# A change to a kernel

A Trainium2 kernel in Tile. Each change is traced through the code before it is run; then its result is given, and at the end why.

## The inputs

From the reference program:

~~~python
D_MODEL = 1024
BATCH = 1
SEQ = 1024
DEPTH = 1
ATTN_HEAD_DIM = 64
ATTN_HEADS = D_MODEL // ATTN_HEAD_DIM
ATTN_KV_HEADS = ATTN_HEADS // 4
ATTN_GROUP = ATTN_HEADS // ATTN_KV_HEADS
WINDOW = 128
MLSTM_HEADS = 8
MLSTM_V_DIM = D_MODEL // MLSTM_HEADS
MLSTM_QK_DIM = MLSTM_V_DIM // 2
MLSTM_CHUNK = 64
CONV_WIDTH = 4
GATE_SOFTCAP = 15.0
D_FF = ((8 * D_MODEL // 3 + 127) // 128) * 128
FFN_RESIDUAL_WEIGHT = 0.5
NORM_EPS = 1e-6
SZ_AQ = ATTN_HEADS * ATTN_HEAD_DIM
SZ_AK = ATTN_KV_HEADS * ATTN_HEAD_DIM
SZ_AV = ATTN_KV_HEADS * ATTN_HEAD_DIM
SZ_MQ = MLSTM_HEADS * MLSTM_QK_DIM
SZ_MK = MLSTM_HEADS * MLSTM_QK_DIM
SZ_MV = MLSTM_HEADS * MLSTM_V_DIM
SZ_MO = MLSTM_HEADS * MLSTM_V_DIM
SZ_MI = MLSTM_HEADS
SZ_MF = MLSTM_HEADS
SZ_GATES = 2 * D_MODEL
F_OFFSET = SPLIT_POINTS[7]
IN_WIDTH = SPLIT_POINTS[8] + SZ_GATES
kernel_name = "hybrid_swa_mlstm_macaron_block"
_drawn_inputs = setup_inputs
def setup_inputs(seed: int = 0) -> dict:
    key = jax.random.key(seed)
    ks = jax.random.split(key, 24)
    f32 = jnp.float32
    def dense(k, fan_in, fan_out):
        return jax.random.normal(k, (DEPTH, fan_in, fan_out), f32) * fan_in ** -0.5
    def gain(k, shape):
        return 1.0 + 0.05 * jax.random.normal(k, shape, f32)
    b_in = 0.02 * jax.random.normal(ks[7], (DEPTH, IN_WIDTH), f32)
    f_bias = jnp.linspace(3.0, 6.0, MLSTM_HEADS, dtype=f32)
    b_in = b_in.at[:, F_OFFSET:F_OFFSET + SZ_MF].add(f_bias)
    return {
        "x": jax.random.normal(ks[0], (BATCH, SEQ, D_MODEL), f32),
        "ffn1_norm": gain(ks[1], (DEPTH, D_MODEL)),
        "ffn1_w_gate": dense(ks[2], D_MODEL, D_FF),
        "ffn1_w_up": dense(ks[3], D_MODEL, D_FF),
        "ffn1_w_down": dense(ks[4], D_FF, D_MODEL),
        "mix_norm": gain(ks[5], (DEPTH, D_MODEL)),
        "w_in": dense(ks[6], D_MODEL, IN_WIDTH),
        "b_in": b_in,
        "attn_sinks": 0.5 * jax.random.normal(ks[8], (DEPTH, ATTN_HEADS), f32),
        "mlstm_conv": jax.random.normal(ks[9], (DEPTH, CONV_WIDTH, SZ_MQ + SZ_MK), f32) * CONV_WIDTH ** -0.5,
        "mlstm_head_norm": gain(ks[10], (DEPTH, MLSTM_HEADS, MLSTM_V_DIM)),
        "w_proj_attn": dense(ks[11], SZ_AQ, D_MODEL),
        "w_proj_mlstm": dense(ks[12], SZ_MV, D_MODEL),
        "w_out": dense(ks[13], D_MODEL, D_MODEL),
        "ffn2_norm": gain(ks[14], (DEPTH, D_MODEL)),
        "ffn2_w_gate": dense(ks[15], D_MODEL, D_FF),
        "ffn2_w_up": dense(ks[16], D_MODEL, D_FF),
        "ffn2_w_down": dense(ks[17], D_FF, D_MODEL),
        "final_norm": gain(ks[18], (D_MODEL,)),
    }
def setup_inputs(seed=0):
    import zlib
    import numpy as np
    out = dict(_drawn_inputs(seed))
    spreads = {}
    factors = {'attn_sinks': 23.659, 'mlstm_head_norm': 4.208, 'ffn2_norm': 3.009}
    for name, (base, spread) in spreads.items():
        noise = np.random.default_rng([zlib.crc32(name.encode()), seed]).standard_normal(out[name].shape)
        drawn = base * np.exp(spread * noise) if base else spread * noise
        out[name] = __import__('jax').numpy.asarray(drawn.astype(out[name].dtype))
    for name, factor in factors.items():
        out[name] = (out[name] * factor).astype(out[name].dtype)
    return out
~~~

## The kernel

This version passes the check below. Parts that the changes do not touch are left out, as marked.

~~~python
from contextlib import ExitStack
import numpy as np
import concourse.bacc as bacc
import concourse.bass as bass
import concourse.tile as tile
from concourse import mybir
from concourse._compat import with_exitstack
from concourse.bass_utils import run_bass_kernel_spmd
F32 = mybir.dt.float32
R32 = mybir.dt.float32r
AF = mybir.ActivationFunctionType
OP = mybir.AluOpType
AX = mybir.AxisListType
PSUM = bass.MemoryType.PSUM
D = 1024
KT = D // 128
# ... lines 17 to 26 stand in the diff
AV_K = (slice(0, 3), slice(3, 6), slice(6, 8))
ATT_US = 1.4
BUB = 2
# ... lines 30 to 36 stand in the diff
T_AQ, T_AK, T_MQ, T_MK, T_MO, T_G = 0, 8, 10, 14, 18, 26
class Weights:
    def __init__(self, nc, pool):
        self.nc, self.pool = nc, pool
        self.plan, self.raw, self.parts = [], {}, {}
        self.loaded = self.split = self.whole = self.next = 0
        self.on_pool = False
    def load_to(self, n):
        while self.loaded < min(n, len(self.plan)):
            key, src = self.plan[self.loaded]
            a, b = src.shape[1:]
            raw = self.pool.tile([128, UNIT], F32, name="wraw", bufs=2)
            v = raw[:, :a * b].rearrange("p (a b) -> p a b", b=b)
            self.nc.sync.dma_start(v, src)
            self.raw[self.loaded] = v
            self.loaded += 1
    def hi_to(self, n):
        n = min(n, len(self.plan))
        self.load_to(n)
        while self.split < n:
            v = self.raw.pop(self.split)
            a, b = v.shape[1:]
            hi = self.pool.tile([128, UNIT], R32, name="whi", bufs=4)
            hv = hi[:, :a * b].rearrange("p (a b) -> p a b", b=b)
            self.nc.scalar.activation(hv, v, AF.Copy)
            self.parts[self.split] = (hv, v)
            self.split += 1
    def split_to(self, n):
        n = min(n, len(self.plan))
        self.hi_to(n)
        while self.whole < n:
            hv, v = self.parts[self.whole]
            a, b = v.shape[1:]
            lo = self.pool.tile([128, UNIT], R32, name="wlo", bufs=4)
            lv = lo[:, :a * b].rearrange("p (a b) -> p a b", b=b)
            (self.nc.gpsimd if self.on_pool else self.nc.vector).tensor_sub(lv, v, hv.bitcast(F32))
            self.parts[self.whole] = (hv, lv)
            self.whole += 1
# ... lines 75 to 102 stand in the diff
        self.next += 1
        self.split_to(i + ahead)
        self.hi_to(i + 1 + ahead)
        return self.parts.pop(i)
@with_exitstack
def layer(ctx, tc, I, out):
    nc = tc.nc
    ctx.enter_context(tc.manual_schedule())
    consts = ctx.enter_context(tc.tile_pool(name="consts", bufs=1))
    slots = ctx.enter_context(tc.tile_pool(name="slots", bufs=1))
    wpool = ctx.enter_context(tc.tile_pool(name="wpool", bufs=1))
# ... lines 114 to 129 stand in the diff
        for k in range(2):
            W.plan.append((("mv", t, k), I["wmv"][t, k]))
    def plan_mix():
        for k in range(3):
            W.plan.append((("av", k), I["wav"][:, AV_K[k]]))
# ... lines 135 to 141 left out
        for d in range(KT):
            W.plan.append((("pa", d), I["wpa"][d]))
# ... lines 144 to 150 left out
            if t < 2:
                plan_tile(T_MQ + t + 2), plan_tile(T_MK + t + 2), plan_mv(t + 2)
        for w in ("pm", "wo"):
            for d in range(KT):
                W.plan.append(((w, d), I["w" + w][d]))
    plan_ffn(1)
    plan_mix()
    plan_mix()
    plan_ffn(2)
    def const(name, shape, dt=F32):
        return consts.tile(shape, dt, name=name)
    gains = const("gains", [128, 4, KT])
    nc.scalar.dma_start(gains, I["gains"])
    mean = const("mean", [128, 2])
    nc.vector.memset(mean, 1.0 / D)
    mhalf = const("mhalf", [128, 8])
# ... lines 167 to 172 left out
    xd = dram.tile([2, 128, KT, HS], F32, name="xd")
    late = {}
    def late_consts(pool):
        t = pool.tile([128, HS], F32, name="nsq", bufs=nbufs(pool))
        j0, j1 = t[:, :256], t[:, 256:]
        nc.gpsimd.iota(j0, pattern=[[1, 256]], base=0, channel_multiplier=-1, allow_small_or_imprecise_dtypes=True)
        def cc(name, shape, dt=F32):
            return const(name, [128] + shape, dt)
        binf = cc("binf", [NF])
        nc.scalar.dma_start(binf, I["binf"])
        bav = cc("bav", [272])
        nc.scalar.dma_start(bav, bass.AP(tensor=I["bav"].tensor, offset=I["bav"].offset, ap=[[0, 128], [1, 272]]))
        sink = cc("sink", [16])
        nc.scalar.dma_start(sink, bass.AP(tensor=I["sinks"].tensor, offset=I["sinks"].offset, ap=[[0, 128], [1, 16]]))
        conv = cc("conv", [8, 4])
        nc.scalar.dma_start(conv, I["conv"])
        hgain = cc("hgain", [8])
        nc.scalar.dma_start(hgain, I["hgain"])
        bhalf = cc("bhalf", [NF])
        nc.vector.tensor_scalar(bhalf, binf, 0.5, None, op0=OP.mult)
        identr = cc("identr", [128], R32)
        amask = cc("amask", [2, 256])
        lmask = cc("lmask", [128], R32)
        selr = cc("selr", [8], R32)
        self_ = cc("self", [8])
        nc.vector.tensor_copy(identr, ident)
        nc.vector.tensor_scalar(lmask, j0[:, :128], 0.0, NEG, op0=OP.is_lt, op1=OP.mult)
        nc.vector.tensor_scalar(j1, j0, 0.0, None, op0=OP.is_gt)
        nc.vector.scalar_tensor_tensor(j1, j0, 128.0, j1, op0=OP.is_le, op1=OP.mult)
        nc.vector.tensor_scalar(amask[:, 0], j1, -1.0, -NEG, op0=OP.add, op1=OP.mult)
# ... lines 203 to 208 left out
        psel = cc("psel", [4, 2, 64], R32)
# ... lines 210 to 213 left out
        nc.vector.tensor_reduce(gmask, ident[:, :32].rearrange("p (c h) -> p c h", c=4), axis=AX.X, op=OP.add)
        nc.vector.tensor_add(gsel, ident[:, 0:8], ident[:, 8:16])
        for q in range(2, 4):
            nc.vector.tensor_add(gsel, gsel, ident[:, 8 * q:8 * q + 8])
        nc.vector.tensor_copy(gselT, ident[:, None, 0:8].to_broadcast([128, 4, 8]))
        kh = dram.tile([128, 4, 2, 128], F32, name="kh")
# ... lines 220 to 226 stand in the diff
    def pump():
        for g in list(bg):
            try:
                next(g)
            except StopIteration:
                bg.remove(g)
    def drain():
        while bg:
            pump()
    def stats(pool, acc, x, first, eng=nc.vector):
        sq = pool.tile([128, HS], F32, name="nsq", bufs=nbufs(pool))[:, :x.shape[-1]]
        nc.scalar.activation(acc if first else sq, x, AF.Square)
        if not first:
            eng.tensor_add(acc, acc, sq)
    def rstd_of(pool, psum, acc, n=4):
        ps = psum.tile([128, n, 2], F32, name="mm")
        for b in range(n):
            for j, a in enumerate(acc):
                nc.tensor.matmul(ps[:, b], a[:, 128 * b:128 * b + 128], mean, start=j == 0, stop=j == len(acc) - 1)
        v = pool.tile([128, 4], F32, name="nv", bufs=1)[:, :n]
        nc.vector.tensor_scalar(v, ps[:, :, 0], EPS, None, op0=OP.add)
        nc.gpsimd.tensor_tensor(v, v, mhalf[:, :n], op=OP.pow)
        yield
        yield
# ... lines 251 to 257 stand in the diff
        for _ in range(wait):
            yield
        for r in rstd_of(pool, psum, [acc]):
# ... lines 261 to 273 stand in the diff
        for _ in range(3):
            yield
        for r in rstd_of(pool, psum, [acc]):
            yield
        prev = None
        for k in range(KT + 1):
            if k < KT:
                t = pool.tile([128, HS], F32, name="nsq", bufs=nbufs(pool))
                nc.vector.scalar_tensor_tensor(t, xs(k), gains[:, which, k:k + 1], r, op0=OP.mult, op1=OP.mult)
                nc.scalar.activation(H[:, k, 0], t, AF.Copy)
            if prev is not None:
                nc.gpsimd.tensor_sub(H[:, k - 1, 1], prev, H[:, k - 1, 0].bitcast(F32))
            prev = t
            yield
    def slot(i, shape, dt=R32):
        return slots.tile([128] + shape, dt, name=f"s{i}")
    def mm3(ps, hi, lo, xh, xl, first, last):
# ... lines 291 to 443 stand in the diff
        late[n] for n in ("binf", "bav", "sink", "conv", "hgain", "bhalf", "identr", "amask", "lmask", "selr", "psel",
                          "gmask", "gsel", "gselT", "kh", "vh"))
    c2 = ExitStack()
    pool = c2.enter_context(tc.tile_pool(name="mix", bufs=1, reuse_waits="tile"))
    psum = c2.enter_context(tc.tile_pool(name="psm", bufs=3, space=PSUM, reuse_waits="tile"))
    def mc(name, shape, dt=F32):
        return pool.tile([128] + shape, dt, name=name)
# ... lines 451 to 453 left out
    C = mc("C", [4, 2, 130])
    nc.gpsimd.memset(C, 0.0)
    GR = mc("GR", [HS], R32)
# ... lines 457 to 461 left out
    def gemm(key, src, ev):
        hi, lo = W.get(key)
        ps = psum.tile([128, HS], F32, name="mm")
        for k in range(KT):
            mm3(ps, hi[:, k], lo[:, k], src[:, k, 0], src[:, k, 1], k == 0, k == KT - 1)
            if k == 3:
                W.mid()
            if k in (1, 3, 5):
                yield 1.3
        later = ev(ps)
        yield 1.3
        if later:
            deferred.append(later)
    deferred = []
    def mix(hf, sH, sO, sQ, H, m0):
        queue = []
        state = {"cur": None, "debt": 0.0}
        def step():
            if state["cur"] is None:
                if not queue:
                    return None
                key, g = queue.pop(0)
                state["cur"] = (key, g)
            try:
                t = next(state["cur"][1])
                while t and deferred:
                    deferred.pop(0)()
                pump()
                return t
            except StopIteration:
                done.add(state["cur"][0])
                state["cur"] = None
                return 0.0
        done = set()
        def fill(us):
            state["debt"] += us
            while state["debt"] > 0:
                t = step()
                if t is None:
# ... lines 501 to 503 left out
        def ensure(*keys):
            for key in keys:
# ... lines 506 to 509 left out
        def add(key, g):
# ... lines 511 to 541 left out
        def av_task():
            parts = [W.get(("av", k), ahead=2 if k < 2 else 1) for k in range(3)]
            pb = {}
            for b in range(4):
                ks = [(b, k) for k in range(KT)]
                if b == 0:
                    ks = [(c, k) for q in AV_K for c in range(2) for k in range(q.start, q.stop)]
                if b == 1:
                    ks = []
                for c, k in ks:
                    if k == 0:
                        pb[c] = psum.tile([128, 272], F32, name="mm")
                    ps = pb[c]
                    hi, lo = parts[k // 3]
                    hi, lo = hi[:, k % 3], lo[:, k % 3]
# ... lines 557 to 570 left out
        def mv_task(t, V):
# ... lines 572 to 574 left out
            parts = [W.get(("mv", t, k)) for k in range(2)]
            nc.gpsimd.memset(V[:, :, :, 128:], 1.0)
            for b in range(4):
                ps = psum.tile([128, 256], F32, name="mm")
                for k in range(KT):
                    hi, lo = parts[k // 4]
                    hi, lo = hi[:, k % 4], lo[:, k % 4]
# ... lines 582 to 589 left out
        def ev_conv(kind, t, dst):
# ... lines 591 to 593 left out
            def ev(ps):
# ... lines 595 to 601 left out
                def later():
                    th = z[:, :HS]
# ... lines 604 to 607 left out
        def gating(xp):
# ... lines 609 to 615 left out
            ti, tf, u, s, s2, L, a, M, wi, wk, cum, em, nM, t0 = (row(i) for i in range(14))
# ... lines 617 to 688 left out
        def attn_rounds(xp, ap, blocks, gate, Ob):
            st = {}
            def scores(i):
# ... lines 692 to 694 left out
                for j in range(4):
                    q = QS[:, s, j, 128 * n:128 * n + 128]
                    nc.tensor.matmul(ps[:, j], q, K[:, s, 0, 128 * n:128 * n + 256], start=j % 2 == 0, stop=False,
                                     skip_group_check=True)
                    nc.tensor.matmul(ps[:, j], q, K[:, s, 1, 128 * n:128 * n + 256], start=False, stop=j % 2 == 1,
                                     skip_group_check=True)
# ... lines 701 to 720 left out
            def scale(i):
# ... lines 722 to 772 left out
            for i in range(N + 4):
                def at(k, *fs):
# ... lines 775 to 838 left out
        def lm_state(xp, lp, t):
# ... lines 840 to 846 left out
            sq = lp.tile([128, HS], F32, name="hr", bufs=1)[:, :128]
            for c in range(4):
                first = hf == 0 and c == 0
                last = hf == 1 and c == 3
# ... lines 851 to 857 left out
                for h in range(2):
                    nc.tensor.matmul(pn[:, h], Wt[:, h, c], V[:, c, h], start=first and h == 0, stop=h == 1,
                                     skip_group_check=True)
# ... lines 861 to 874 left out
            dn = y[:, :, :, 128]
# ... lines 876 to 962 left out
        with ExitStack() as cl:
            xp = cl.enter_context(tc.tile_pool(name=f"psl{hf}", bufs=5, space=PSUM, reuse_waits="tile"))
            lp = cl.enter_context(tc.tile_pool(name=f"lst{hf}", bufs=1, reuse_waits="tile"))
# ... lines 966 to 971 left out
            def run(*gens):
                gens = list(gens)
                while gens:
                    for g in list(gens):
                        try:
                            next(g)
# ... lines 978 to 980 left out
            def add_mo(t):
                for hd in (2 * t, 2 * t + 1):
                    add(("mo", hd), gemm(("in", T_MO + hd), H,
# ... lines 984 to 987 left out
            for t in range(4):
                if t < 3:
                    add_mo(t + 1)
                for j in G1_FILL[t]:
                    add(("g1", j), gemm(("in", T_G + 8 + j), H,
                                        lambda ps, j=j: ev_tanh(T_G + 8 + j, mg[0][:, 8 + j])(ps)))
                gens = [lm_state(xp, lp, t)]
                if t < 3:
                    gens.append(lm_weights(xp, lp, t + 1))
                run(*gens)
            ensure(*[("g1", j) for j in range(8)])
        MG = slot(sH, [KT, 2, HS])
        def ev_pm(d):
            def ev(ps):
                t = mg[0][:, 8 + d]
                nc.vector.scalar_tensor_tensor(t, t, 1.0, ps, op0=OP.add, op1=OP.mult)
                nc.vector.scalar_tensor_tensor(t, t, 0.5, m0[:, d], op0=OP.mult, op1=OP.add)
                nc.scalar.activation(MG[:, d, 0], t, AF.Copy)
                nc.vector.tensor_sub(MG[:, d, 1], t, MG[:, d, 0].bitcast(F32))
            return ev
        for d in range(KT):
            add(("pm", d), gemm(("pm", d), HM, ev_pm(d)))
# ... lines 1010 to 1012 left out
    with ExitStack() as c3:
        op = c3.enter_context(tc.tile_pool(name="res", bufs=1, reuse_waits="tile"))
        two.append(op)
        xb = pool.tile([128, KT, HS], F32, name="m0", bufs=1)
        for k in range(KT):
            nc.sync.dma_start(xb[:, k], xd[1, :, k])
        Hcur = slot(1, [KT, 2, HS])
        bg.append(norm(op, psum, lambda k: xb[:, k], 1, Hcur))
        xr = {}
        def xload(d):
            if d < KT:
                xr[d] = op.tile([128, HS], F32, name="xr", bufs=2)
                nc.sync.dma_start(xr[d], xd[0, :, d])
        def ev_res(d):
            def ev(ps):
                nc.vector.scalar_tensor_tensor(xr[d], ps, 0.5, xr[d], op0=OP.mult, op1=OP.add)
                nc.sync.dma_start(xd[0, :, d], xr[d])
            return ev
        xload(0)
        for d in range(KT):
            xload(d + 1)
            for _ in gemm(("wo", d), MG, ev_res(d)):
                pump()
        drain()
    m0 = pool.tile([128, KT, HS], F32, name="m0", bufs=1)
    MG = mix(1, 1, 0, 2, Hcur, m0)
# ... lines 1039 to 1071 stand in the diff
        for _ in range(0 if p == end else 2):
# ... lines 1073 to 1096 stand in the diff
            stats(pool, fa[h][:, own], x, d == 0)
            fa[p] = [fa[h][:, own]]
        if h == 1:
# ... lines 1100 to 1106 stand in the diff
    r = {}
    r["x"] = c(i["x"][0].T.reshape(KT, 128, 2, HS).transpose(2, 1, 0, 3))
    for n in (1, 2):
        g = i[f"ffn{n}_w_gate"][0].reshape(KT, 128, FT, 128)
        u = i[f"ffn{n}_w_up"][0].reshape(KT, 128, FT, 128)
        r[f"gu{n}"] = c(np.stack([g, u], 0).transpose(3, 2, 0, 1, 4))
        r[f"dn{n}"] = c(i[f"ffn{n}_w_down"][0].reshape(FT, 128, KT, 128).transpose(2, 1, 0, 3))
    def per_part(v):
        return c(v.reshape(-1, 128).T)
    r["gains"] = c(np.stack([per_part(v) for v in (i["ffn1_norm"][0], i["mix_norm"][0], i["ffn2_norm"][0],
                                                   i["final_norm"])], 1))
    w, b = i["w_in"][0], i["b_in"][0]
    at = np.cumsum([0, 1024, 256, 256, 512, 512, 1024, 1024, 8, 8, 2048])
    part = {n: slice(at[j], at[j + 1]) for j, n in enumerate(("aq", "ak", "av", "mq", "mk", "mv", "mo", "mi", "mf", "g"))}
    heads = [(2 * p + s) * 4 + j for p in range(2) for j in range(4) for s in range(2)]
    perm = np.concatenate([np.arange(64) + 64 * h for h in heads])
    fcols = np.concatenate([at[0] + perm] + [np.arange(part[n].start, part[n].stop) for n in ("ak", "mq", "mk", "mo", "g")])
    r["win"] = c(w[:, fcols].reshape(KT, 128, NF, 128).transpose(2, 1, 0, 3))
    r["binf"] = per_part(b[fcols])
    tcols = np.concatenate([np.arange(part[n].start, part[n].stop) for n in ("av", "mi", "mf")])
    r["wav"] = c(w[:, tcols].reshape(KT, 128, 272).transpose(1, 0, 2))
    r["bav"] = c(b[tcols])
    r["wmv"] = c(w[:, part["mv"]].reshape(2, 4, 128, 4, 256).transpose(3, 0, 2, 1, 4))
    r["bmv"] = c(b[part["mv"]])
# ... lines 1131 to 1136 left out
def kernel(**inputs):
    arrays = _lay_out({n: np.asarray(v) for n, v in inputs.items()})
    nc = bacc.Bacc("TRN2", target_bir_lowering=False, num_devices=1)
    I = {n: nc.dram_tensor(n, a.shape, mybir.dt.from_np(a.dtype), kind="ExternalInput").ap() for n, a in arrays.items()}
    out = nc.dram_tensor("out_0_dram", (2, 128, KT, HS), F32, kind="ExternalOutput").ap()
    with tile.TileContext(nc) as tc:
        layer(tc, I, out)
    r = run_bass_kernel_spmd(nc, [arrays], core_ids=[0])
    y = np.asarray(r.results[0]["out_0_dram"])
    return np.ascontiguousarray(y.transpose(2, 1, 0, 3).reshape(D, S).T.reshape(1, S, D))
~~~

## The check

Each version is built for the chip and then run in the instruction-level simulator with its race detector on. The run must end, and the outputs must be finite and agree with the reference within bounds. A version can fail by a data race, a semaphore race, a deadlock, NaN or inf, wrong values, a read of memory that it has not written, or a refusal by the build. The simulator fills memory that was never written with NaN and refuses most reads of bytes that still belong to an earlier tile. Tile gives a tile its slot at its first write; tiles of one tag take their slots in the order in which the code first writes them, while other ready work may be reordered; a deadlock over slots is found when the kernel is built. The race detector takes semaphore waits and drains, with what follows from them, as order. Queue order serves between TensorE's matmuls and transposes, except in the row-tile case below; on another engine it does not order a compute instruction's write after an earlier compute instruction's read, whatever the distance. It also counts as data races, when nothing orders them, two engines on one PSUM bank and 32-partition quadrant, reads included; two matmuls from different row tiles of one tiling mode into one bank and quadrant; and two Pool instructions in which different Q7 cores both read or both write the same 16 partitions, the cores being counted from each operand's start partition. A wait on an engine's compute instruction covers its earlier compute instructions. Most reads of SBUF or PSUM bytes last written under another tensor's name are refused, padding included.

## Change 1, to the kernel above

~~~diff
--- before.py
+++ after.py
@@ -17,10 +17,13 @@
 S = 1024
 HS = S // 2
 FT = 2816 // 128
-GROUPS = (6, 6, 5, 5)
+CHUNK = 4
 HALVES = ((0, HS), (HS, HS))
 QUARTERS = ((HS, HS // 2), (HS + HS // 2, HS // 2))
 UNIT = D
+CHUNKS = [(0, FT % CHUNK)] + [(f, CHUNK) for f in range(FT % CHUNK, FT, CHUNK)]
+RING = 24
+PRODUCTS = (1, 2, 6, 7, 4, 5, 3)
 EPS = 1e-6
 NEG = -1e30
 NF = 42
@@ -30,7 +33,7 @@
 GATE_US = 3.9
 GATE_N = 4
 WARM = 3
-SHIFT = 3
+SHIFT = 12
 LM_US = 2.0
 G1_FILL = (range(0, 1), range(1, 3), range(3, 5), range(5, 8))
 ATT_FILL = (range(0, 4), range(4, 8))
@@ -75,28 +78,6 @@
             self.load_to(self.whole + 2)
     def mid(self):
         self.split_to(self.split)
-    def start(self, n, between):
-        tiles = []
-        for key, src in self.plan[:n]:
-            raw = self.pool.tile([128, UNIT], F32, name="wraw", bufs=2)
-            hi = self.pool.tile([128, UNIT], R32, name="whi", bufs=4)
-            lo = self.pool.tile([128, UNIT], R32, name="wlo", bufs=4)
-            a, b = src.shape[1:]
-            tiles.append([t.rearrange("p (a b) -> p a b", b=b) for t in (raw, hi, lo)] + [src, a // 2])
-        for part in range(2):
-            for raw, hi, lo, src, m in tiles:
-                s = slice(m * part, m * part + m)
-                self.nc.sync.dma_start(raw[:, s], src[:, s])
-            between[part]()
-        for part in range(2):
-            for raw, hi, lo, src, m in tiles:
-                s = slice(m * part, m * part + m)
-                self.nc.scalar.activation(hi[:, s], raw[:, s], AF.Copy)
-                self.nc.vector.tensor_sub(lo[:, s], raw[:, s], hi[:, s].bitcast(F32))
-            between[2 + part]()
-        for i, (raw, hi, lo, src, m) in enumerate(tiles):
-            self.parts[i] = (hi, lo)
-        self.loaded = self.split = self.whole = n
     def get(self, key, ahead=2):
         i = self.next
         assert self.plan[i][0] == key, (self.plan[i][0], key)
@@ -114,16 +95,9 @@
     dram = ctx.enter_context(tc.tile_pool(name="dram", bufs=1, space=bass.MemoryType.DRAM))
     W = Weights(nc, wpool)
     def plan_ffn(n):
-        gu, dn = I[f"gu{n}"], I[f"dn{n}"]
-        f0 = 0
-        for g, G in enumerate(GROUPS):
-            for f in range(f0, f0 + G):
-                for w in range(2):
-                    W.plan.append(((n, "gu", f, w), gu[f, :, w]))
-            for r in range(2 if g == len(GROUPS) - 1 else 1):
-                for d in range(KT):
-                    W.plan.append(((n, "dn", g, d), dn[d, :, f0:f0 + G]))
-            f0 += G
+        for c, (f0, G) in enumerate(CHUNKS):
+            for d in [d for _ in range(2 if c == len(CHUNKS) - 1 else 1) for d in range(0, KT, 2)]:
+                W.plan.append(((n, "dn", f0, d), I[f"dn{n}"][d:d + 2, :, f0:f0 + G].rearrange("d p f c -> p d (f c)")))
     def plan_tile(t):
         W.plan.append((("in", t), I["win"][t]))
     def plan_mv(t):
@@ -220,7 +194,9 @@
         vh = dram.tile([128, 4, 128], F32, name="vh")
         late.update(locals())
     def nbufs(p):
-        return 2 if p in two else 4
+        return RING if p in wide else 2 if p in two else 4
+    def temp(p, dt=F32):
+        return p.tile([128, HS], dt, name="nsq", bufs=nbufs(p))
     two = []
     wide = []
     bg = []
@@ -251,7 +227,7 @@
         ps = psum.tile([128, 128 * n], F32, name="mm")
         for b in range(n):
             nc.tensor.transpose(ps[:, 128 * b:128 * b + 128], v[:, b:b + 1].to_broadcast([128, 128]), ident)
-        r = pool.tile([128, HS], F32, name="nr", bufs=2 if pool in wide else 1)[:, :128 * n]
+        r = (temp(pool) if pool in wide else pool.tile([128, HS], F32, name="nr", bufs=1))[:, :128 * n]
         nc.scalar.activation(r, ps, AF.Copy)
         yield r
     def rstd_task(pool, psum, acc, dst, wait):
@@ -261,13 +237,9 @@
             if r is not None:
                 dst.append(r)
             yield
-    def gained(x, which, k, H):
-        g = gains[:, which, k:k + 1]
-        nc.scalar.activation(H[:, k, 0], x, AF.Copy, scale=g)
-        nc.vector.scalar_tensor_tensor(H[:, k, 1], x, g, H[:, k, 0].bitcast(F32), op0=OP.mult, op1=OP.subtract)
     def norm(pool, psum, xs, which, H, acc=None, eng=nc.vector):
         if acc is None:
-            acc = pool.tile([128, HS], F32, name="nacc", bufs=nbufs(pool) // 2)
+            acc = temp(pool) if pool in wide else pool.tile([128, HS], F32, name="nacc", bufs=nbufs(pool) // 2)
             for k in range(KT):
                 stats(pool, acc, xs(k), k == 0, eng)
                 yield
@@ -291,153 +263,291 @@
         nc.tensor.matmul(ps, hi, xh, start=first, stop=False)
         nc.tensor.matmul(ps, hi, xl, start=False, stop=False)
         nc.tensor.matmul(ps, lo, xh, start=False, stop=last)
-    def ffn(n, pool, psum, X, H, R, done):
-        gs0 = 0
-        pend = []
-        def evac(f, w, h, ps, o, t):
-            def go():
-                if w == 0:
-                    nc.vector.tensor_mul(t, ps, R[h])
-                    nc.scalar.activation(ps, t, AF.Tanh, scale=0.5)
-                    nc.vector.scalar_tensor_tensor(t, ps, 1.0, t, op0=OP.add, op1=OP.mult)
+    def operands():
+        t = [slot(i, [KT, 2, HS]) for i in range(3)]
+        own = {}
+        def of(p):
+            if p == 3:
+                return lambda k, i: own[k][i]
+            i, k0 = {1: (0, 0), 2: (0, 4), 6: (1, 0), 7: (1, 4), 4: (2, 0), 5: (2, 4)}[p]
+            return lambda k, i_=None: t[i][:, k0 + k, i_]
+        return {p: of(p) for p in PRODUCTS}, own
+    def parted(x, hi, lo):
+        nc.scalar.activation(hi, x, AF.Copy)
+        nc.vector.tensor_sub(lo, x, hi.bitcast(F32))
+    def mixed(pool, Xn, op, own):
+        for k in range(4):
+            own[k] = [temp(pool, R32) for _ in range(2)]
+            t = temp(pool)
+            nc.gpsimd.tensor_sub(t, Xn[4 + k][1], Xn[k][1])
+            parted(Xn[4 + k][1], *own[k])
+            nc.gpsimd.tensor_sub(Xn[k][1], Xn[k][1], Xn[k][0])
+            nc.gpsimd.tensor_add(Xn[k][0], Xn[k][0], t)
+            nc.gpsimd.tensor_sub(Xn[4 + k][0], Xn[4 + k][0], Xn[k][0])
+            parted(Xn[k][0], op[6](k, 0), op[6](k, 1))
+            yield
+            parted(t, op[7](k, 0), op[7](k, 1))
+            parted(Xn[4 + k][0], op[4](k, 0), op[4](k, 1))
+            parted(Xn[k][1], op[5](k, 0), op[5](k, 1))
+            yield
+    def gate_up(n, pool, psum, op, gd, lead, tail):
+        gu, S2 = I[f"gu{n}"], FT // 2
+        raw, parts, st = {}, {}, {}
+        def load(s, m, half):
+            if s < S2:
+                if (m, half) == (0, 0):
+                    t = wpool.tile([128, UNIT], F32, name="wraw", bufs=2)
                 else:
-                    nc.vector.tensor_mul(t, t, ps)
-                    nc.vector.tensor_mul(t, t, R[h])
-                    nc.scalar.activation(o[:, 0], t, AF.Copy)
-                    nc.vector.tensor_sub(o[:, 1], t, o[:, 0].bitcast(F32))
-            pend.append((h, go))
-        def settle():
-            while pend and len(R) > pend[0][0]:
-                pend.pop(0)[1]()
-        for g, G in enumerate(GROUPS):
-            ga = slot(2 if n == 1 else 1, [4, 2, S])
-            gb = pool.tile([128, 2, 2, S], R32, name="gb", bufs=1)
-            def gv(i):
-                return ga[:, i] if i < 4 else gb[:, i - 4]
+                    t = pool.tile([128, UNIT], F32, name="wr", bufs=4)
+                nc.sync.dma_start(t.rearrange("p (w x) -> p w x", w=2),
+                                  gu[2 * s + m, :, :, 4 * half:4 * half + 4].rearrange("p w k c -> p w (k c)"))
+                raw[s, m, half] = t
+        def split(s, p):
+            if s == S2:
+                return
+            src = raw[s, *{1: (0, 0), 2: (0, 1), 6: "S2", 7: (0, 0), 4: (1, 1), 5: (1, 0), 3: (0, 1)}[p]]
+            hi = wpool.tile([128, UNIT], R32, name="whi", bufs=4)
+            lo = wpool.tile([128, UNIT], R32, name="wlo", bufs=4)
+            parted(src, hi, lo)
+            parts[s, p] = [t.rearrange("p (w k c) -> p w k c", w=2, k=4) for t in (hi, lo)]
+        def sums(s):
+            if s < S2:
+                a11, a21, a22 = raw[s, 0, 0], raw[s, 1, 0], raw[s, 1, 1]
+                raw[s, "S", "2"] = t = pool.tile([128, UNIT], F32, name="wr", bufs=4)
+                nc.gpsimd.tensor_sub(a11, a11, a21)
+                nc.gpsimd.tensor_sub(t, a22, a11)
+                nc.gpsimd.tensor_add(a21, a21, a22)
+        def last_sum(s):
+            if s < S2:
+                nc.gpsimd.tensor_sub(raw[s, 0, 1], raw[s, 0, 1], raw[s, "S", "2"])
+        def product(s, p, w, first):
+            key = {1: "A", 2: "A", 6: "C", 7: "C", 4: "C", 5: "B", 3: "B"}[p]
+            if first:
+                st[s, key, w] = psum.tile([128, HS], F32, name="mm")
+            ps = st[s, key, w]
+            hi, lo = (t[:, w] for t in parts[s, p])
+            for k in range(4):
+                for j, (a, x) in enumerate(((hi, 0), (hi, 1), (lo, 0))):
+                    nc.tensor.matmul(ps, a[:, k], op[p](k, x), start=first and k == 0 and j == 0, stop=k == 3 and j == 2,
+                                     skip_group_check=not first)
+            return ps
+        def gated(s, m, half, z, w, src):
+            if w == 0:
+                st["th"] = temp(pool)
+                nc.scalar.activation(st["th"], z[0], AF.Tanh, scale=0.5)
+            else:
+                th = st.pop("th")
+                nc.vector.scalar_tensor_tensor(th, th, 1.0, z[0], op0=OP.add, op1=OP.mult)
+                nc.vector.tensor_mul(th, th, z[1])
+                nc.sync.dma_start(gd[2 * s + m, :, half * HS:(half + 1) * HS], th)
+        def group(s, p):
+            for w in range(2):
+                ps = product(s, p, w, p in (1, 6, 5))
+                if p == 1:
+                    st[s, "s1", w] = t = temp(pool)
+                    nc.scalar.activation(t, ps, AF.Copy)
+                elif p == 2:
+                    st[s, "z", w] = ps
+                    gated(s, 0, 0, [st.get((s, "z", v)) for v in range(2)], w, p)
+                elif p in (6, 7):
+                    st[s, f"u{p}", w] = t = temp(pool)
+                    nc.vector.tensor_add(t, ps, st[s, "s1", w])
+                else:
+                    key, m, half = {4: ("s1", 1, 0), 5: ("u7", 1, 1), 3: ("u6", 0, 1)}[p]
+                    z = st[s, key, w]
+                    nc.vector.tensor_add(z, ps, z)
+                    gated(s, m, half, [st[s, key, v] for v in range(2)], w, p)
+                pump()
+        def behind(s, p):
+            if p == 1:
+                sums(s)
+            elif p == 2:
+                last_sum(s)
+                load(s + 1, 0, 0)
+            elif p == 6:
+                load(s + 1, 0, 1)
+            elif p == 4:
+                load(s + 1, 1, 0)
+            elif p == 5:
+                load(s + 1, 1, 1)
+        for s, m, half in ((0, 0, 0), (0, 0, 1)):
+            load(s, m, half)
+        yield
+        for s, m, half in ((1, 0, 0), (1, 0, 1), (0, 1, 0), (0, 1, 1)):
+            load(s, m, half)
+        for s in range(2):
+            for p in (1, 2):
+                split(s, p)
+        order = [(s, p) for s in range(2) for p in (1, 2)]
+        order += [(s, p) for s in range(S2) for p in PRODUCTS if s > 1 or p not in (1, 2)]
+        rest = iter(order[4:])
+        yield
+        sums(0)
+        last_sum(0)
+        for j, (s, p) in enumerate(order):
+            if j == 4:
+                for _ in lead:
+                    pass
+            group(s, p)
+            if j < 4:
+                next(lead, None)
+                next(lead, None)
+            nxt = next(rest, None)
+            if nxt:
+                split(*nxt)
+                if nxt[0] == 0 and nxt[1] == 6:
+                    load(1, 0, 1)
+                elif nxt[0] == 0 and nxt[1] == 3:
+                    load(1, 1, 1)
+                    sums(1)
+                    last_sum(1)
+                    load(2, 0, 0)
+                elif nxt[0] == 0 and nxt[1] == 4:
+                    load(1, 1, 0)
+                elif nxt[0] > 0 :
+                    behind(*nxt)
+            if s == S2 - 1:
+                tail(p)
+    def ffn(n, pool, psum, op, gd, X, loadx, lead, done):
+        chunk = {}
+        def fetch(c):
+            f0, G = CHUNKS[c]
+            t = slot((0, 1, 2, 1, 2, 1)[c], [4, 2, S])
+            chunk[c] = t
+            src = []
+            pieces = [(i, h) for h in range(2) for i in range(G)]
+            for j in range(len(pieces) + 2):
+                if j < len(pieces):
+                    i, h = pieces[j]
+                    src.append(temp(pool))
+                    nc.sync.dma_start(src[-1], gd[f0 + i, :, h * HS:(h + 1) * HS])
+                if j >= 2:
+                    i, h = pieces[j - 2]
+                    parted(src[j - 2], t[:, i, 0, h * HS:(h + 1) * HS], t[:, i, 1, h * HS:(h + 1) * HS])
+                yield
+        def tail(p):
+            if p == 2:
+                bg.append(fetch(0))
+            elif p == 4:
+                W.load_to(1)
+            elif p == 5:
+                W.split_to(1)
+            elif p == 3:
+                W.split_to(2)
+        g = gate_up(n, pool, psum, op, gd, lead, tail)
+        yield from g
+        drain()
+        for j in range(2):
+            loadx(j // 2, j % 2)
+        at = 2
+        def down(c, d, p, unit, hold=True):
+            f0, G = CHUNKS[c]
+            hi, lo = (u[:, d % 2] for u in unit)
+            ps = psum.tile([128, p[1]], F32, name="mm")
             for i in range(G):
-                f = gs0 + i
-                head = g == 0 and i == 0
-                wt = [W.get((n, "gu", f, 0))]
-                tt = {}
-                if head:
-                    wt.append(W.get((n, "gu", f, 1)))
+                x = chunk[c][:, i, :, p[0]:p[0] + p[1]]
+                w = slice(128 * i, 128 * i + 128)
+                mm3(ps, hi[:, w], lo[:, w], x[:, 0], x[:, 1], i == 0, i == G - 1)
+            x = X[d][p[0] // HS][:, p[0] % HS:p[0] % HS + p[1]]
+            nc.vector.scalar_tensor_tensor(x, ps, 0.25, x, op0=OP.mult, op1=OP.add)
+        last = len(CHUNKS) - 1
+        for c, (f0, G) in enumerate(CHUNKS):
+            if c < last:
+                bg.append(fetch(c + 1))
+            W.on_pool = c == last and n == 2
+            if c < last:
+                for d in range(KT):
+                    if d % 2 == 0:
+                        unit = W.get((n, "dn", f0, d))
                     for h in range(2):
-                        pp = [psum.tile([128, HS], F32, name="mm") for w in range(2)]
-                        for k in range(KT):
-                            for w in range(2):
-                                hi, lo = wt[w]
-                                mm3(pp[w], hi[:, k], lo[:, k], H[h][:, k, 0], H[h][:, k, 1], k == 0, k == KT - 1)
-                            if h and k % 2 == 1:
-                                pump()
+                        if at < 16:
+                            loadx(at // 2, at % 2)
+                            at += 1
+                        down(c, d, HALVES[h], unit)
                         W.mid()
-                        t = pool.tile([128, HS], F32, name="nsq", bufs=4)
-                        for w in range(2):
-                            evac(f, w, h, pp[w], gv(i)[:, :, h * HS:(h + 1) * HS], t)
-                        settle()
-                    continue
-                if f == 2 and n == 1:
-                    late_consts(pool)
-                for w, h in ((0, 0), (0, 1), (1, 0), (1, 1)):
-                    if w == len(wt):
-                        wt.append(W.get((n, "gu", f, 1)))
-                    hi, lo = wt[w]
-                    ps = psum.tile([128, HS], F32, name="mm")
-                    for k in range(KT):
-                        mm3(ps, hi[:, k], lo[:, k], H[h][:, k, 0], H[h][:, k, 1], k == 0, k == KT - 1)
+                        pump()
+                drain()
+                continue
+            for p in HALVES:
+                quarter = {}
+                for d in range(KT):
+                    if d % 2 == 0:
+                        unit = W.get((n, "dn", f0, d))
+                    if n == 2 and p == HALVES[1] and d >= KT // 2:
+                        quarter[d] = unit
+                        continue
+                    down(c, d, p, unit)
                     W.mid()
-                    if w == 0:
-                        tt[h] = pool.tile([128, HS], F32, name="nsq", bufs=4)
-                    evac(f, w, h, ps, gv(i)[:, :, h * HS:(h + 1) * HS], tt[h])
+                    done(d, p)
                     pump()
-                    settle()
-            assert not pend
-            last = g == len(GROUPS) - 1
-            W.on_pool = last and n == 2
-            def down(d, part, unit):
-                hi, lo = unit
-                ps = {p: psum.tile([128, p[1]], F32, name="mm") for p in part}
-                def go(i, p):
-                    x = gv(i)[:, :, p[0]:p[0] + p[1]]
-                    mm3(ps[p], hi[:, i], lo[:, i], x[:, 0], x[:, 1], i == 0, i == G - 1)
-                for p in part:
-                    for i in range(G - 1):
-                        go(i, p)
-                W.mid()
-                for p in part:
-                    go(G - 1, p)
-                    x = X[:, d, p[0]:p[0] + p[1]]
-                    nc.vector.scalar_tensor_tensor(x, ps[p], 0.25, x, op0=OP.mult, op1=OP.add)
-                    if last:
-                        done(d, p)
-                pump()
-                if last:
                     pump()
-            def unit(d):
-                return W.get((n, "dn", g, d))
-            if not last:
-                for d in range(KT):
-                    down(d, HALVES, unit(d))
-            else:
-                for d in range(KT):
-                    down(d, HALVES[:1], unit(d))
-                for d in range(KT if n == 1 else KT // 2):
-                    down(d, HALVES[1:], unit(d))
-                if n == 2:
-                    units = {}
-                    for p in QUARTERS:
-                        for d in range(KT // 2, KT):
-                            if p == QUARTERS[0]:
-                                units[d] = unit(d)
-                            down(d, (p,), units[d])
-            gs0 += G
+                for q in QUARTERS if quarter else ():
+                    for d, unit in quarter.items():
+                        down(c, d, q, unit)
+                        done(d, q)
+                        pump()
+                        pump()
+    gd = dram.tile([FT, 128, S], F32, name="gd")
     with ExitStack() as c1:
         pool = c1.enter_context(tc.tile_pool(name="ffn1", bufs=1, reuse_waits="tile"))
         psum = c1.enter_context(tc.tile_pool(name="ps1", bufs=8, space=PSUM, reuse_waits="tile"))
-        X = pool.tile([128, KT, S], F32, name="X")
-        def xs(h):
-            return lambda k: X[:, k, h * HS:(h + 1) * HS]
         wide.append(pool)
         for _ in range(SHIFT):
             ps = psum.tile([128, HS], F32, name="mm")
             for b in range(WARM):
                 nc.tensor.matmul(ps[:, 128 * b:128 * b + 128], ident, ident, start=True, stop=True)
-        H = [slot(0, [KT, 2, HS]), slot(1, [KT, 2, HS])]
-        sq = slot(2, [2, KT, HS], F32)
-        R = []
-        def load(h, ks):
+        op, own = operands()
+        X = [[None, None] for k in range(KT)]
+        def loadx(k, h):
+            X[k][h] = temp(pool)
+            nc.sync.dma_start(X[k][h], I["x"][h, :, k])
+        def normed(h, r, ks=range(KT)):
             for k in ks:
-                nc.sync.dma_start(xs(h)(k), I["x"][h, :, k])
-        def prepare(h, ks):
-            for k in ks:
-                gained(xs(h)(k), 0, k, H[h])
-        def finish(h):
-            for _ in range(3 * h):
+                nc.vector.scalar_tensor_tensor(X[k][h], X[k][h], gains[:, 0, k:k + 1], r, op0=OP.mult, op1=OP.mult)
+                if h == 0:
+                    o = op[1 + k // 4]
+                    parted(X[k][h], o(k % 4, 0), o(k % 4, 1))
                 yield
+        def lead():
+            acc = temp(pool)
             for k in range(KT):
-                nc.scalar.activation(sq[:, h, k], xs(h)(k), AF.Square)
-                if k:
-                    nc.vector.tensor_add(sq[:, h, 0], sq[:, h, 0], sq[:, h, k])
-            yield from rstd_task(pool, psum, sq[:, h, 0], R, 2)
-        W.start(2, (lambda: load(0, range(2)), lambda: load(0, range(2, KT)),
-                    lambda: prepare(0, range(2)), lambda: prepare(0, range(2, KT))))
-        load(1, range(KT))
-        W.load_to(4)
-        bg.extend(finish(h) for h in range(2))
-        prepare(1, range(2))
-        pump()
-        prepare(1, range(2, KT))
+                stats(pool, acc, X[k][1], k == 0, nc.gpsimd)
+                if k % 4 == 3:
+                    yield
+            for r in rstd_of(pool, psum, [acc]):
+                yield
+            for _ in normed(1, r):
+                pass
+            yield
+            yield from mixed(pool, X, op, own)
+            late_consts(pool)
+        for k in range(KT):
+            loadx(k, 0)
+        f1 = ffn(1, pool, psum, op, gd, X, loadx, lead(), lambda d, p: done1(d, p))
+        next(f1)
+        for k in range(KT):
+            loadx(k, 1)
+        acc = temp(pool)
+        for k in range(KT):
+            stats(pool, acc, X[k][0], k == 0)
+        for r in rstd_of(pool, psum, [acc]):
+            pass
+        for _ in normed(0, r):
+            pass
+        next(f1)
         Hm = []
         def done1(d, p):
             h = p[0] // HS
-            nc.sync.dma_start(xd[h, :, d], X[:, d, h * HS:(h + 1) * HS])
+            nc.sync.dma_start(xd[h, :, d], X[d][h])
             if h == 0:
                 if d == 0:
                     Hm.append(slot(0, [KT, 2, HS]))
-                    Hm.append(pool.tile([128, HS], F32, name="nacc", bufs=nbufs(pool) // 2))
-                stats(pool, Hm[1], X[:, d, :HS], d == 0)
+                    Hm.append(temp(pool))
+                stats(pool, Hm[1], X[d][0], d == 0)
                 if d == KT - 1:
-                    bg.append(norm(pool, psum, xs(0), 1, Hm[0], acc=Hm[1]))
-        ffn(1, pool, psum, X, H, R, done1)
+                    bg.append(norm(pool, psum, lambda k: X[k][0], 1, Hm[0], acc=Hm[1]))
+        for _ in f1:
+            pass
         drain()
         Hcur = Hm[0]
     (binf, bav, sink, conv, hgain, bhalf, identr, amask, lmask, selr, psel, gmask, gsel, gselT, kh, vh) = (
@@ -1039,33 +1149,61 @@
     c2.close()
     pool = ctx.enter_context(tc.tile_pool(name="ffn2", bufs=1, reuse_waits="tile"))
     psum = ctx.enter_context(tc.tile_pool(name="ps2", bufs=8, space=PSUM, reuse_waits="tile"))
-    X = pool.tile([128, KT, S], F32, name="X")
+    wide.append(pool)
+    X = [[None, None] for k in range(KT)]
+    def loadx(k, h):
+        X[k][h] = temp(pool)
+        nc.sync.dma_start(X[k][h], xd[h, :, k])
+    t0 = slot(0, [KT, 2, HS])
+    acc = [temp(pool) for h in range(2)]
+    r0 = []
+    def early():
+        for k in range(KT):
+            stats(pool, acc[0], X[k][0], k == 0, nc.gpsimd)
+            if k % 2:
+                yield
+        for r in rstd_of(pool, psum, acc[:1]):
+            yield
+        for k in range(KT):
+            nc.vector.scalar_tensor_tensor(X[k][0], X[k][0], gains[:, 2, k:k + 1], r, op0=OP.mult, op1=OP.mult)
+            parted(X[k][0], t0[:, k, 0], t0[:, k, 1])
+            yield
     for k in range(KT):
-        nc.sync.dma_start(X[:, k, HS:], xd[1, :, k])
-        nc.sync.dma_start(X[:, k, :HS], xd[0, :, k])
-    def xs2(h):
-        return lambda k: X[:, k, h * HS:(h + 1) * HS]
-    H = [slot(0, [KT, 2, HS]), slot(2, [KT, 2, HS])]
-    R = []
-    wide.append(pool)
-    acc = [pool.tile([128, HS], F32, name="nacc", bufs=2) for h in range(2)]
-    def ready(h, k):
-        x = xs2(h)(k)
-        gained(x, 2, k, H[h])
-        stats(pool, acc[h], x, k == 0)
+        loadx(k, 0)
+    bg.append(early())
+    loadx(0, 1)
     for d in range(KT):
         hi, lo = W.get(("wo", d))
+        if d < KT - 1:
+            loadx(d + 1, 1)
         ps = psum.tile([128, HS], F32, name="mm")
         for k in range(KT):
             mm3(ps, hi[:, k], lo[:, k], MG[:, k, 0], MG[:, k, 1], k == 0, k == KT - 1)
             if k == 3:
                 W.mid()
-        x = X[:, d, HS:]
+            if k in (2, 5):
+                pump()
+        x = X[d][1]
         nc.vector.scalar_tensor_tensor(x, ps, 0.5, x, op0=OP.mult, op1=OP.add)
-        ready(0, d)
-        ready(1, d)
-    for h in range(2):
-        bg.append(rstd_task(pool, psum, acc[h], R, 1 + 4 * h))
+        nc.sync.dma_start(xd[1, :, d], x)
+        stats(pool, acc[1], x, d == 0)
+        pump()
+    drain()
+    t = [t0, slot(1, [KT, 2, HS]), slot(2, [KT, 2, HS])]
+    own = {}
+    def operand(p):
+        if p == 3:
+            return lambda k, i: own[k][i]
+        i, k0 = {1: (0, 0), 2: (0, 4), 6: (1, 0), 7: (1, 4), 4: (2, 0), 5: (2, 4)}[p]
+        return lambda k, x: t[i][:, k0 + k, x]
+    op = {p: operand(p) for p in PRODUCTS}
+    def lead2():
+        for r in rstd_of(pool, psum, acc[1:]):
+            yield
+        for k in range(KT):
+            nc.vector.scalar_tensor_tensor(X[k][1], X[k][1], gains[:, 2, k:k + 1], r, op0=OP.mult, op1=OP.mult)
+        yield
+        yield from mixed(pool, X, op, own)
     fa = {}
     end = QUARTERS[1]
     def final(p):
@@ -1073,24 +1211,23 @@
             yield
         for r in rstd_of(pool, psum, fa[p], p[1] // 128):
             yield
+        h, c = p[0] // HS, slice(p[0] % HS, p[0] % HS + p[1])
         for k in range(KT):
-            x = X[:, k, p[0]:p[0] + p[1]]
+            x = X[k][h][:, c]
             if p != HALVES[0]:
                 (nc.gpsimd if k % 4 == 1 else nc.vector).tensor_mul(x, x, r)
             else:
                 nc.vector.scalar_tensor_tensor(x, x, gains[:, 3, k:k + 1], r, op0=OP.mult, op1=OP.mult)
-            if k % 2:
-                nc.sync.dma_start(out[p[0] // HS, :, k - 1:k + 1, p[0] % HS:p[0] % HS + p[1]],
-                                  X[:, k - 1:k + 1, p[0]:p[0] + p[1]])
+            nc.sync.dma_start(out[h, :, k, c], x)
             yield
     def done2(d, p):
         h = p[0] // HS
         if d == 0:
-            fa[h] = pool.tile([128, HS], F32, name="nacc", bufs=2)
+            fa[h] = temp(pool)
         own = slice(p[0] - h * HS, p[0] - h * HS + p[1])
-        x = X[:, d, p[0]:p[0] + p[1]]
+        x = X[d][h][:, own]
         if p == end and d == KT - 1:
-            sq = pool.tile([128, HS], F32, name="nacc", bufs=2)[:, :p[1]]
+            sq = temp(pool)[:, :p[1]]
             stats(pool, sq, x, True)
             fa[p] = [fa[h][:, own], sq]
         else:
@@ -1100,7 +1237,8 @@
             nc.scalar.activation(x, x, AF.Copy, scale=gains[:, 3, d:d + 1])
         if d == KT - 1:
             bg.append(final(p))
-    ffn(2, pool, psum, X, H, R, done2)
+    for _ in ffn(2, pool, psum, op, gd, X, loadx, lead2(), done2):
+        pass
     drain()
 def _lay_out(i):
     c = np.ascontiguousarray
~~~

### Trace

1. Hunks, in order:
 - Constants: `CHUNK`, `CHUNKS`, `RING = 24`, `PRODUCTS`; `SHIFT` goes from 3 to 12.
 - `Weights.start` removed.
 - `plan_ffn`: only "dn" units remain, [128, 2, G*128].
 - `nbufs`, `temp`: tag `nsq` gets 24 slots in a wide pool.
 - `rstd_of`, `norm`: `nr` and `nacc` become `temp` in wide pools; `gained` removed.
 - `ffn` is replaced by `operands`, `parted`, `mixed`, `gate_up` and a new `ffn`. They touch tags `wraw`(2), `wr`(4), `whi`(4), `wlo`(4), `nsq`, `mm`, slots s0 to s2 and DRAM `gd`.
 - ffn1 set-up, `lead`, `done1`: X becomes 16 ring tiles.
 - ffn2 set-up: `early`, the `wo` loop, `lead2`.
 - `final`, `done2` and the call: indexing per tile.

2. `CHUNKS`: FT = 22, 22 % 4 = 2, so (0,2),(2,4),(6,4),(10,4),(14,4),(18,4), six entries against the six in `(0, 1, 2, 1, 2, 1)[c]`. A dn unit has 2*512 = 1024 = UNIT elements, or 512 for the first chunk. The last chunk is planned twice over d = 0,2,4,6, as `for p in HALVES` asks. The keys match.

3. Is the seven-product algebra right? `sums` gives raw00 = A11-A21 (S3), t = A22-S3 (S2), raw10 = A21+A22 (S1); `last_sum` gives A12-S2 (S4). `mixed` gives t = B22-B12, X[k][1] = B12-B11, X[k][0] = B11+t (T2), X[4+k][0] = B21-T2, which is -T4. Outputs: p2 holds P1+P2; p4 is s1+P6+P7+(-P4 standard); p5 is u7+P5; p3 is u6+P5+P3. All four blocks are the standard ones, with (m, half) = (0,0),(1,0),(1,1),(0,1). The 0.25 factor matches tanh-form silu times 0.5. Values agree.

4. PSUM: p1, p6 and p5 start a tile; p2, p7, p4 and p3 add to it with start=False. The Trainium skill's PSUM page says bits stay set until the next `first_mm` over that bank and quadrant, and that `last_mm` has no effect. Each tile has its own bank, so no other group's start clears them. The `s1` copy reads after the p1 matmuls, and Tile serialises the later write. At most A, C and B pairs plus helpers are live in 8 banks.

5. `wr` tag in ffn1: loads (0,0,1),(1,0,1),(0,1,0),(0,1,1) fill four slots. `sums(0)` needs a fifth tile. The first copy of raw(1,0,1) was last read by `split(1, 2)`, so its slot is free. Split (0,6) frees S2 for `load(1, 0, 1)`; (0,4) frees one for `load(1,1,0)`; (0,5) and (0,3) free those for `load(1,1,1)` and S2 of s=1. Middle trip s=2: at `behind(2,1)` 201, 210 and 211 are live plus S2, four. Last trip s=10: further loads are guarded by `s < S2`. This fits.

6. `wraw` and `whi` in ffn1: raw000 and raw100 take both `wraw` slots; `load(2, 0, 0)` comes after split (0,7), the last reader of raw000. Four split pairs are live at `order[j..j+3]`, and the split for j+4 follows `group` j. `W` has loaded nothing yet: `next`, `loaded`, `split` and `whole` are 0 until `tail(4)` calls `W.load_to(1)`, when all gate splits of s=10 were issued at group (10,6). Both tags are safe in ffn1.

7. `nsq` ring: 16 X tiles + two pairs of s1 + own[0] pair + t = 23 of 24 at the start of `mixed`, with r, acc and th dead. Afterwards each k frees four and keeps two. Down phase: 16 X + 3 fetch tiles, later acc, r and two norm temporaries, about 21. It fits. Pool space: 24*2 + 4*4 = 64 KiB plus nv, against X 32 + gb 16 + nsq 8 + nacc 4 + nr 4 = 64 KiB before; no growth.

8. Slots s0 to s2: `fetch(0)` writes s0 after group (10,2), the last reader of op[1] and op[2]. `fetch(1)` on s1 and `fetch(2)` on s2 follow the end of `gate_up`; `fetch(3)` on s1 comes after chunk 1's matmuls. X is reloaded two ahead of `down` (at = 2 at the first of 16). Each of these reads follows its write.

9. `gate_up` in ffn2 shares `wraw`, `whi` and `wlo` with `W`. Does `W` hold any of them when it begins? The plan runs `plan_mix()`, then `plan_ffn(2)`, so the entries after ("wo",7) are the dn units of chunk 0. `get` has no stop at that boundary: `self.split_to(i + ahead)` and `self.hi_to(i + 1 + ahead)`, with ahead = 2, and `self.load_to(self.whole + 2)` after each split. The only limit is `min(n, len(self.plan))`.

10. With i the index of ("wo",7), after `W.get(("wo", 7))`: whole = i+2, so dn d=0 has hi and lo; split = i+3, so dn d=2 has hi, with its raw still kept in `parts` for the later `tensor_sub(lv, v, ...)`; loaded = i+4, so dn d=4's raw is loaded and unread. `wraw` has bufs=2: both slots belong to dn d=2 and dn d=4. `whi` also holds two of its four slots and `wlo` one.

11. Who frees them? `W.mid()` in the `wo` loop only repeats `split_to(self.split)`, which can finish lo of dn d=2. At d=7, k == 3, whole becomes i+3, and the inner `load_to(whole + 2)` then loads index i+5 into the slot just freed. This corrects step 10: both `wraw` slots now hold dn d=4 and d=6, and `whi` and `wlo` each hold dn d=0 and d=2.

12. No further `W` call precedes `gate_up(2, ...)`; the next are in `tail`, at s = 10. Its first load, `load(0, 0, 0)`, takes a new `wraw` tile. Both slots wait for readers in `hi_to` and `split_to` issued from `tail` or the down phase, after all gate splits. `split(0, 1)` needs that load. The ScalarE and VectorE work that would free a slot stands behind `parted` on those queues. Moving it forward would not help: its `whi` and `wlo` tiles are first written after the gate ones of the same tags. Load waits for release, release waits for load: a cycle.

13. `whi` alone repeats it: two slots held by dn units until `down`, while `gate_up` issues four splits before its first group; the third waits for matmuls after the whole gate phase.

14. Remaining places: `final` and `done2` index X[d][h] consistently, and `xd[1, :, d]` is stored before its reload. In `done2`, d == 0 occurs only with the full halves, so each `fa[h]` is allocated once.

15. Ranking: algebra, PSUM and ffn1 slots closed. The cycle over `wraw` at the start of ffn2 is certain on every schedule and is met at build, before any value exists. The forecast is a slot deadlock.

Verdict before the run: it deadlocks (chance of passing: 4 in 100).

### Result

The version deadlocked.

~~~text
DeadlockException: Deadlock detected!
Tile wraw_13722 (needed by I-13723, InstDMACopy from kernel.py::302) is waiting for a slot of tag 'wraw' (without tag= or offset=, a tile's tag is its name) of pool 'wpool' (bufs=2); all of that tag's slots are held by wraw_13665, wraw_13701.
If the tiles on a line above must be live at the same time, raise bufs= for their tag or give some of them another tag.
  line 1280, in kernel: with tile.TileContext(nc) as tc:
~~~

## Trying a fix

Steps 9 to 12 found this fault. The message's `wraw_13722`, needed by `I-13723`, is the tile of `load(0, 0, 0)` in the second `gate_up`; the holders `wraw_13665` and `wraw_13701` are the dn d=4 and d=6 loads. The look-ahead has to end at ("wo", 7), and `tail` needs counts relative to `W.next`.

~~~diff
--- before.py
+++ after.py
@@ -131,5 +131,4 @@
     plan_mix()
     plan_mix()
-    plan_ffn(2)
     def const(name, shape, dt=F32):
         return consts.tile(shape, dt, name=name)
@@ -430,9 +429,9 @@
                 bg.append(fetch(0))
             elif p == 4:
-                W.load_to(1)
+                W.load_to(W.next + 1)
             elif p == 5:
-                W.split_to(1)
+                W.split_to(W.next + 1)
             elif p == 3:
-                W.split_to(2)
+                W.split_to(W.next + 2)
         g = gate_up(n, pool, psum, op, gd, lead, tail)
         yield from g
@@ -1205,4 +1204,5 @@
         yield
         yield from mixed(pool, X, op, own)
+    plan_ffn(2)
     fa = {}
     end = QUARTERS[1]
~~~

The plan now ends at ("wo", 7) during the `wo` loop, so `min(n, len(self.plan))` stops all look-ahead and `gate_up` finds `wraw`, `whi` and `wlo` without pending dn units. In ffn1 `W.next` is 0 at `tail`, so its counts stay. In ffn2 the same counts follow the last gate splits. No space is added. What remains is a fault the deadlock hid: the simulator has not yet judged races or rounding of the seven-product form. Chance of passing: 77 in 100.

The patched version passed the check.

The run confirms that the whole patch removes the deadlock; the patched version was not run on a chip. It cures the fault, and gives up the look-ahead into the second FFN's down units during the `wo` loop. The run does not test the relative counts alone: without them the three `tail` calls would do nothing in that pass, and `W.get` would still load the units. The try says that the look-ahead "has to end at ("wo", 7)", which is too strict: the message itself names more slots for the tag or another tag, and neither was tried.

## Why change 1 failed

All slots of a tag are held, so a new tile must wait for a release. If every release needs an instruction that itself needs the new tile's data, or a later tile of the same tags, no order exists. The message reports the held slots; the order of first writes within a tag keeps the releases behind the new tile.

Before the change the FFN's gate and up weights came through `W.get` like all others, so a unit loaded ahead was also the next one used.

On a chip. The build stops while the instructions are being ordered, so no program exists and nothing reaches a chip.

The trace in hindsight. Steps 9 to 12 decided it, and the real cause was reached.

False steps:
- Step 11, "then loads index i+5": `load_to(i+5)` loads up to index i+4, which is dn d=6; the unit named is right.
- Step 12, "issued from `tail` or the down phase": in the failing version the `tail` calls do nothing in this pass, since the counters are already larger, so only the down phase reads the holders.
- Step 13, "the third waits for matmuls after the whole gate phase": two `whi` slots remain for gate splits, so the third waits for the matmuls of `group(0, 1)`, which need only the first split. The patched version holds no dn tile there.

The failing build stopped at `wraw`, so it tested none of the closings on values and races. The patched version passed with those lines unchanged, which bears out that they bring no fault the check sees.

To carry over. When a new phase takes tiles from tags that a prefetcher also uses, count what the prefetcher still holds at the phase's first allocation, following its look-ahead across the plan boundary. Check also that calls with absolute counts such as `load_to(1)` still do something on the second pass.
